# A change to a kernel

A Trainium2 kernel in raw Bass. Each change is traced through the code before it is run; then its result is given, and at the end why.

## The inputs

From the reference program:

~~~python
D_MODEL = 1024
BATCH = 1
SEQ = 256
DEPTH = 2
CHUNK = 64
Q_BLOCK = 128
N_A_LAYERS = DEPTH // 2
N_B_LAYERS = DEPTH - N_A_LAYERS
SSM_GROUP = 16
SSM_GROUPS = D_MODEL // SSM_GROUP
SSM_STATE = 64
DT_MIN = 0.001
DT_MAX = 0.1
N_HEADS = 16
QK_NOPE_DIM = 64
QK_ROPE_DIM = 32
V_HEAD_DIM = 64
Q_LORA_RANK = 256
KV_LORA_RANK = 256
ROPE_THETA = 10000.0
ATTN_SCALE = 1.0 / math.sqrt(QK_NOPE_DIM + QK_ROPE_DIM)
D_FF = ((8 * D_MODEL + 3 * 256 - 1) // (3 * 256)) * 256
EPS = 1e-6
HEAD_DIM = 64
MEM_LEN = 256
MEM_HEADS = 4
MEM_W = MEM_HEADS * HEAD_DIM
MIX_W = D_MODEL
BR_W = MIX_W - MEM_W
A_HEADS = BR_W // HEAD_DIM
B_HEADS = BR_W // (2 * HEAD_DIM)
LORA_W = 64
LORA_A = 64
N_A = DEPTH // 2
N_B = DEPTH - N_A
A_SHIFT = 3 * BR_W + LORA_W + LORA_A
A_IN = A_SHIFT + BR_W + 2 * MEM_W
B_IN = 2 * BR_W + 2 * MEM_W
NORM_EPS = 1e-6
LNX_EPS = 64e-5
_drawn_inputs = setup_inputs
def setup_inputs(seed=0):
    out = dict(first_inputs(seed))
    for name, value in second_inputs(seed + 1).items():
        if name != "x":
            out[name + "_2"] = value
    return out
def setup_inputs(seed=0):
    import zlib
    import numpy as np
    out = dict(_drawn_inputs(seed))
    spreads = {}
    factors = {'norm1_g': 7.839,
     'norm2_g': 2.709,
     's5_lam_re': 200.0,
     's5_b_glu': 8.0,
     'kv_ada_b': 3.423,
     'kv_norm_g': 8.0,
     'kv_a_norm_g': 8.0,
     'k_nope_norm_g': 8.0,
     'k_rope_norm_g': 8.0,
     'mla_q_norm_g': 8.0,
     'mla_q_nope_norm_g': 8.0,
     'mla_q_rope_norm_g': 8.0,
     'mem_norm_2': 8.0,
     'a_lnx_b_2': 22.008,
     'b_lam_k1_2': 25.53,
     'post_norm_2': 2.799,
     'a_w2_2': 8.0,
     'a_a0_2': 8.0,
     'a_a2_2': 3.308,
     'a_k_k_2': 8.0,
     'a_k_a_2': 8.0,
     'a_r_k_2': 2.908,
     'a_lnx_w_2': 8.0,
     'kv_norm_2': 8.0,
     'b_lam_q2_2': 2.921,
     'b_lam_k2_2': 32.109,
     'b_subln_2': 22.161}
    for name, (base, spread) in spreads.items():
        noise = np.random.default_rng([zlib.crc32(name.encode()), seed]).standard_normal(out[name].shape)
        drawn = base * np.exp(spread * noise) if base else spread * noise
        out[name] = __import__('jax').numpy.asarray(drawn.astype(out[name].dtype))
    for name, factor in factors.items():
        out[name] = (out[name] * factor).astype(out[name].dtype)
    return out
~~~

## The kernel

This version passes the check below. Parts that the changes do not touch are left out, as marked.

~~~python
from contextlib import ExitStack
import math
import numpy as np
import concourse.bass as bass
from concourse import mybir
F32 = mybir.dt.float32
I32 = mybir.dt.int32
ALU = mybir.AluOpType
ACT = mybir.ActivationFunctionType
AX_X = mybir.AxisListType.X
P = 128
T = 256
D = 1024
# ... lines 14 to 17 left out
G5, P5, N5 = 64, 16, 64
L5 = 8
C5 = T // L5
J5 = G5 // 2
BJ = 8
# ... lines 23 to 25 left out
RKV = RQ = 256
# ... lines 27 to 47 left out
EARLY = 24
# ... lines 49 to 63 left out
def shape_constants():
    p = np.arange(P)
    parts = {}
# ... lines 67 to 113 left out
CONST_AT, CONSTANTS = shape_constants()
CONST_KEEP = CONST_AT["same_chunk"][0]
# ... lines 116 to 136 left out
def blocks_kernel(nc, a, constants, out):
    ctx = ExitStack()
    with ctx:
        def sb(name, n):
            return ctx.enter_context(nc.sbuf_tensor(name, [P, n], F32))
        const_sb = sb("const_sb", CONST_KEEP)
# ... lines 143 to 147 left out
        xT = sb("xT", KC * T)
        hT = sb("hT", KC * T)
        sq = sb("sq", KC * T)
# ... lines 151 to 156 left out
        psum = ctx.enter_context(nc.psum_tensor("psum", [P, 8, 512], F32))
        sems = {}
        def done(name):
            if name not in sems:
                sems[name] = ctx.enter_context(nc.semaphore(name))
            return sems[name]
        filled = [done(f"bank{b}_filled") for b in range(8)]
        emptied = [done(f"bank{b}_emptied") for b in range(8)]
        panel_landed = [done(f"panel{i}_landed") for i in range(2 * RING)]
        ada_landed = [done(f"ada_panel{i}_landed") for i in range(ARING + RING)]
        POOLS = {"a": [0, 1, 2, 3], "b": [4, 5, 6, 7], "s": [0, 1, 2], "ada": [3], "late": [4, 5, 6], "gates": [7]}
        turns = dict.fromkeys(POOLS, 0)
        bank_uses = [0] * 8
# ... lines 170 to 174 left out
            def step(self):
                self.n += 1
                self.last = (done(self.name), self.n)
                return done(self.name), 1
            def signals(self, name):
                made[name] = made.get(name, 0) + 1
                self.last = (done(name), made[name])
                return done(name), 1
            def empties(self, key):
                b, n = use[key]
                self.last = (emptied[b], n)
                return emptied[b], 1
        def next_bank(key, pool="a"):
            b = POOLS[pool][turns[pool] % len(POOLS[pool])]
            turns[pool] += 1
            n = bank_uses[b]
            bank_uses[b] += 1
            use[key] = (b, n + 1)
            return emptied[b], n
        def fills(key):
            return filled[use[key][0]], 1
        def filled_at(key):
            b, n = use[key]
            return filled[b], n
        def emptied_at(key):
            b, n = use[key]
            return emptied[b], n
        def bank_of(key):
            return psum[:, use[key][0], :]
        def carve(base, n):
            return arena[:, base:base + n]
# ... lines 206 to 208 left out
        ident, ones, half = con("ident"), con("ones"), con("half")
        VEC_AT, VEC_N = vector_rows()
        VEC_LOADS = [sum(x[0] == i for x in VEC_AT.values()) for i in range(3)]
        def col(name, j):
            i, r, _ = VEC_AT[name]
            return vec[:, i * P + r + j:i * P + r + j + 1]
        def cols(name, j, k):
            i, r, _ = VEC_AT[name]
# ... lines 217 to 221 left out
        ADA_ORDER = [0, 1, 2, 3, 6, 4, 5]
        rstd = stat[:, 2 * T:3 * T]
        xT3 = xT[:, :].rearrange("p (k t) -> p k t", t=T)
        hT3 = hT[:, :].rearrange("p (k t) -> p k t", t=T)
        sq3 = sq[:, :].rearrange("p (k t) -> p k t", t=T)
        CA_N = J5 * L5 * P5
# ... lines 228 to 234 stand in the diff
        group_rep = carve(o + 3 * P + 64, 4 * P)[0:G5, :].rearrange("g (m n) -> g m n", n=P)
        o += 7 * P + 64
        const5 = carve(o, CONST_HIDDEN - CONST_KEEP)
        o += CONST_HIDDEN - CONST_KEEP
        grp = carve(o, 4 * G5).rearrange("p (m g) -> p m g", g=G5)
        gmod = carve(o + 4 * G5, 2 * G5).rearrange("p (m g) -> p m g", g=G5)
        o += 6 * G5
        assert o <= 3 * 2048, o
        c_half = carve(3 * 2048, 2 * J5 * 2 * P5).rearrange("p (i j r q) -> p i j r q", i=2, r=2, q=P5)
# ... lines 244 to 255 stand in the diff
        skip = acc[:, 1024:1024 + G5 * P5][0:P5, :]
        o += 4 * 1024
        spread8 = carve(o, P)
        o += P
        bb = carve(o, 2 * J5 * P5).rearrange("p (i j q) -> p i j q", i=2, q=P5)
        o += 2 * J5 * P5
        powr = carve(o, 9 * J5).rearrange("p (k j) -> p k j", j=J5)
        o += 9 * J5
        ss = carve(o, 24).rearrange("p (m s) -> p m s", s=L5)
        o += 24
        assert o <= ARENA, o
        ct = acc[:, 0:1024].rearrange("p (i j q) -> p i j q", i=2, q=P5)
        bt = acc[:, 1024:2048].rearrange("p (i j q) -> p i j q", i=2, q=P5)
        small = stat[:, 0:21 * J5].rearrange("p (m j) -> p m j", j=J5)
        powi = stat[:, 21 * J5:30 * J5].rearrange("p (k j) -> p k j", j=J5)
        step4 = small[:, 0:4, :].rearrange("p (e i) j -> p e i j", e=2)
        row_late = rows[:, :]
# ... lines 273 to 279 stand in the diff
            at, n = CONST_AT[name]
            return const5[:, at - CONST_KEEP:at - CONST_KEEP + n]
# ... lines 282 to 413 left out
        def memory(l):
# ... lines 415 to 417 left out
            def key(u):
                r, c, _ = head(u)
# ... lines 420 to 481 left out
        place, turn, before = [], [], []
        for i, (_, _, key) in enumerate(weights):
# ... lines 484 to 500 left out
        def _(eng):
            pe = Program("tensor")
            def mm(dst, w, x, first=True, last=True):
                return eng.matmul(dst, w, x, start=first, stop=last)
# ... lines 505 to 508 left out
            def vector_columns(i, pool):
                eng.wait_ge(done(f"vectors{i}_landed"), 16 * VEC_LOADS[i])
                eng.wait_ge(*next_bank(("vec", i), pool))
                eng.transpose(bank_of(("vec", i))[:, 0:VEC_N[i]], rows[0:VEC_N[i], i * P:(i + 1) * P],
                              ident[0:VEC_N[i], 0:VEC_N[i]]).then_inc(*fills(("vec", i)))
# ... lines 514 to 523 left out
            def coefficient_columns(m):
                rr = slice(2 * J5 * m, 2 * J5 * (m + 1))
                for h in range(2):
                    eng.wait_ge(*next_bank(("raw", m, h), "b"))
                    ps = bank_of(("raw", m, h)).rearrange("p (q x) -> p q x", x=2 * J5)
                    for q in range(P5 // 2):
                        at = P5 // 2 * h + q
                        if m == 0:
                            last = eng.transpose(ps[:, q, :], raw[rr, :].rearrange("x (n q) -> x n q", q=P5)[:, :, at],
                                                 ident[rr, rr])
                        else:
                            for r in range(2):
# ... lines 536 to 544 stand in the diff
                    slot, _ = ada_slot(i)
                    if i == 0:
                        eng.wait_ge(done("c_act_ready"), 1)
                    eng.wait_ge(*ada_here(i))
                    if k == 0:
                        eng.wait_ge(*next_bank(("row", blk), "ada"))
                    ps = bank_of(("row", blk))
                    for x in range(4):
                        last = mm(ps[32 * x:32 * x + 32, :], c_act[:, k:k + 1].to_broadcast([P, 32]),
                                  early_slots[slot][:, x * 512:(x + 1) * 512], k == 0, k == KC - 1)
                    last.then_inc(*(fills(("row", blk)) if k == KC - 1 else pe.signals("early_used")))
# ... lines 556 to 562 left out
            def ada_rows(blk, pool="a"):
                eng.wait_ge(done("ada_used"), KC * (blk - EARLY // KC + 1))
                eng.wait_ge(*next_bank(("row", blk), pool))
                ps = bank_of(("row", blk))
# ... lines 567 to 581 stand in the diff
                        eng.wait_ge(*emptied_at(("raw", 1, h)))
                key = ("kern", b // 2)
                if b % 2 == 0:
                    eng.wait_ge(*next_bank(key, "b"))
                for y in range(2):
                    for i in range(2):
                        for x in range(4):
                            jj = 4 * y + x
                            ps = bank_of(key)[32 * x:32 * x + 32, (2 * (b % 2) + y) * P:(2 * (b % 2) + y + 1) * P]
                            last = mm(ps, c_half[:, i, BJ * b + jj, :, :].rearrange("p r q -> p (r q)"),
                                      aB[b % 2][:, i, jj, :], i == 0, i == 1)
                last.then_inc(*(fills(key) if b % 2 else pe.signals("ab_taken")))
            def kernel_columns(i):
                eng.wait_ge(*emptied_at(("kern", i)))
                eng.wait_ge(done("skip_ready"), 1)
                eng.wait_ge(*next_bank(("kernT", i), "b"))
                ps = bank_of(("kernT", i))
# ... lines 599 to 638 stand in the diff
                ps = bank_of(("U", i)).rearrange("p (x n) -> p x n", n=P)
# ... lines 640 to 675 stand in the diff
            def own_inputs(kh, r):
                eng.wait_ge(*next_bank(("y5", kh, r), "b"))
                for x in range(4):
                    for k4 in range(4):
                        g = 32 * kh + 8 * k4 + 2 * x + r
# ... lines 681 to 697 stand in the diff
                        for k4 in (2 * (b % 2), 2 * (b % 2) + 1):
                            for r in range(2):
                                j, n5 = 16 * kh + 4 * k4 + x, slice(r * N5, (r + 1) * N5)
# ... lines 701 to 739 left out
            for i in range(2, 4):
# ... lines 741 to 751 stand in the diff
                for k in range(chunks):
                    eng.wait_ge(done(sig), count(k))
                    last = mm(ps[:, 0:T], ones, src[:, k, :], k == 0, k == chunks - 1)
# ... lines 755 to 1294 left out
        def _(sp):
# ... lines 1296 to 1303 left out
            def load_vectors(tiles):
                for name, (tile, r, n) in VEC_AT.items():
                    if tile in tiles:
                        src, width = vector_source(name)
                        sp.dma_start(rows[r:r + n, tile * P:tile * P + width], src)\
                          .then_inc(done(f"vectors{tile}_landed"), 16)
            for dst, src in ((lam_rows[:, 0, :], a["s5_lam_re"][0].rearrange("(j r) n -> j (r n)", r=2)),
                             (lam_rows[:, 1, :], a["s5_lam_im"][0].rearrange("(j r) n -> j (r n)", r=2)),
                             (lam_rows[:, 2, 0:2], a["s5_log_dt"][0].rearrange("(j r) -> j r", r=2))):
                sp.dma_start(dst, src).then_inc(done("poles_landed"), 16)
# ... lines 1314 to 1316 left out
            sp.wait_ge(done("rows_clear"), 1)
            load_vectors((0,))
            x4 = a["x"][0].rearrange("(c s) (k n) -> k c s n", s=L5, k=4)
            for k in range(4):
                sp.dma_start(xC_in[32 * k:32 * k + 32, :, :], x4[k]).then_inc(done("xc_landed"), 16)
            for m, x in enumerate(("s5_c_re", "s5_c_im")):
                sp.dma_start(raw[(2 + m) * J5:(3 + m) * J5, :], a[x][0].rearrange("(j r) q n -> j (r q n)", r=2))\
                  .then_inc(done("c_landed"), 16)
            groups = [a["norm1_g"][0], a["ada_b"][0, 0:D], a["ada_b"][0, D:2 * D], a["s5_d"][0]]
# ... lines 1326 to 1332 stand in the diff
                    if key[0] == "down":
                        sp.wait_ge(done("down_used"), (NDN - 1) * key[1] + key[2] + 1)
                    else:
                        sp.wait_ge(*filled_at(key))
                if place[i] >= RING:
                    key = weights[i][2]
                    sp.wait_ge(*filled_at(("gt", 3) if key[1] == 0 else ("s1", H1 - 1)))
# ... lines 1340 to 1348 stand in the diff
                load(i)
            for i in range(RING, len(weights)):
                load(i)
            for i in range(4):
                sp.wait_ge(done("result_ready"), i + 1)
                sp.dma_start(out[0][i // 2 * P:(i // 2 + 1) * P, i % 2 * 512:i % 2 * 512 + 512],
                             out_rows[:, i // 2, i % 2 * 512:i % 2 * 512 + 512]).then_inc(done("out_written"), 16)
            sp.wait_ge(done("out_written"), 16 * 4)
        @block.vector
        def _(eng):
            v = Program("vector")
            V = nc.vector
            def tt(dst, x, y, op):
                return V.tensor_tensor(dst, x, y, op)
# ... lines 1363 to 1367 left out
            def ada_panel():
# ... lines 1369 to 1378 left out
                else:
                    eng.wait_ge(done("ada_used"), i - EARLY)
                    stt(acc[:, :], w, c_act[:, k:k + 1], acc[:, :], ALU.mult, ALU.add).then_inc(*v.signals("ada_used"))
            def ada_bias(blk):
                to = ADA_ORDER[blk]
# ... lines 1384 to 1397 left out
            def square_half(n, h):
                eng.wait_ge(done("squares"), [0, 8, 12, 16][n] + 2 * h + 2)
                V.tensor_reduce(sq_half[h], sq3[:, 4 * h:4 * h + 4, :].rearrange("p k t -> p t k"), AX_X, ALU.add)\
# ... lines 1401 to 1406 stand in the diff
                    .then_inc(*v.empties(("vec", i)))
            eng.wait_ge(*filled_at("lam"))
# ... lines 1409 to 1417 left out
            V.reciprocal(small[:, 13, :], small[:, 12, :]).then_inc(*v.step())
            V.memset(powr[:, 0, :], 1.0).then_inc(*v.step())
            V.memset(powi[:, 0, :], 0.0).then_inc(*v.step())
# ... lines 1421 to 1444 left out
            tt(powr[:, 1, :], small[:, 9, :], small[:, 11, :], ALU.mult).then_inc(*v.step())
            tt(powi[:, 1, :], small[:, 9, :], small[:, 10, :], ALU.mult).then_inc(*v.step())
            eng.wait_ge(*v.last)
            ts(small[:, 14, :], powr[:, 1, :], -1.0, None, ALU.add).then_inc(*v.step())
            tt(small[:, 16, :], powi[:, 1, :], li, ALU.mult).then_inc(*v.step())
            tt(small[:, 17, :], powi[:, 1, :], lr, ALU.mult).then_inc(*v.step())
# ... lines 1451 to 1454 left out
            tt(small[:, 15, :], small[:, 15, :], small[:, 16, :], ALU.subtract).then_inc(*v.step())
# ... lines 1456 to 1459 left out
            for m in (1, 2, 4):
# ... lines 1461 to 1470 left out
                tt(powr[:, m + 1:2 * m + 1, :], q[0], q[1], ALU.subtract).then_inc(*v.step())
                tt(powi[:, m + 1:2 * m + 1, :], q[2], q[3], ALU.add).then_inc(*v.step())
            for h in range(2):
                eng.wait_ge(*emptied_at(("raw", 0, h)))
# ... lines 1475 to 1483 left out
            tt(bb[:, 1, :, :], q[2], q[3], ALU.subtract).then_inc(*v.signals("bb_ready"))
            def products(js, ks, x, y, op, dst, half):
                n = js.stop - js.start
                at = 2048 * half + 128 * (js.start % BJ)
                q = [tmp5[:, at + 1024 * m:at + 1024 * m + 128 * n].rearrange("p (j k q) -> p j k q", k=L5, q=P5)
                     for m in range(2)]
                for t, (pw, co) in zip(q, (x, y)):
                    tt(t, pw[:, ks, js].rearrange("p k j -> p j k").unsqueeze(3).to_broadcast([P, n, L5, P5]),
                       co[:, js, :].unsqueeze(2).to_broadcast([P, n, L5, P5]), ALU.mult).then_inc(*v.step())
                eng.wait_ge(*v.last)
                return V.tensor_tensor(dst, q[0], q[1], op)
# ... lines 1495 to 1501 stand in the diff
                dst = aB[b % 2].rearrange("p i j (k q) -> p i j k q", q=P5)
                if 0 in parts:
# ... lines 1504 to 1557 stand in the diff
            V.tensor_copy(st[:, 1, :, :], BU[:, 0, :, :]).then_inc(*v.step())
# ... lines 1559 to 1590 stand in the diff
            modulation(0, 0, 4, cols("norm2_g", 0, KC))
            key = ("gt", 3)
            eng.wait_ge(*filled_at(key))
            V.tensor_copy(hT[:, 4 * T:8 * T].rearrange("p (k c t) -> p t k c", c=C5, t=L5)[:, 4:8],
# ... lines 1595 to 1604 left out
            def inverse_root(key):
                eng.wait_ge(*emptied_at(key))
                V.reciprocal(rstd, stat[:, T:2 * T]).then_inc(*v.step())
# ... lines 1608 to 1640 left out
            def attend(at, steps=None):
                for u in steps or range(at.n + LAG + 1):
# ... lines 1643 to 1647 left out
                    if 1 <= u <= at.n:
                        w = u - 1
                        eng.wait_ge(*emptied_at(("s", at.name, w)))
                        V.reciprocal(at.soft[:, 2, w:w + 1], at.soft[:, 1, w:w + 1]).then_inc(*v.step())
# ... lines 1652 to 1905 left out
            for l in range(1, 6):
                for g in range(NU // 8):
# ... lines 1908 to 1911 left out
                    for key, x in pair:
                        b, _ = use[(key, l, g)]
# ... lines 1914 to 2037 left out
            V.reciprocal(rstd[0:HB], stat[0:HB, T:2 * T]).then_inc(*v.signals("sub_rstd"))
# ... lines 2039 to 2058 left out
            V.reciprocal(row_rms[:, 2, :], row_rms[:, 1, :]).then_inc(*v.step())
# ... lines 2060 to 2066 left out
        def _(eng):
            s = Program("scalar")
            def act(dst, x, f, **k):
                return eng.activation(dst, x, f, **k)
            eng.dma_start(const_sb[:, :], constants[:, 0:CONST_KEEP]).then_inc(done("const_landed"), 16)
            eng.dma_start(const5, constants[:, CONST_KEEP:CONST_HIDDEN]).then_inc(done("const5_landed"), 16)
# ... lines 2073 to 2087 left out
            for h in range(2):
# ... lines 2089 to 2091 left out
                for r in range(2):
                    n5 = slice(r * N5, (r + 1) * N5)
                    act(c_half[n5, :, :, r, qs], ps[n5], ACT.Copy).then_inc(*s.step())
# ... lines 2095 to 2101 stand in the diff
                .then_inc(*s.empties("xstat"))
            def take_row(blk, row):
                eng.wait_ge(*filled_at(("row", blk)))
                act(row, bank_of(("row", blk)), ACT.Copy).then_inc(*s.empties(("row", blk)))
            def take_columns(blk):
                eng.wait_ge(*filled_at(("ada", blk)))
# ... lines 2108 to 2128 stand in the diff
                act(toep[:, L5 - 1, i * 512:(i + 1) * 512], bank_of(("kernT", i)), ACT.Copy)\
                    .then_inc(*s.empties(("kernT", i)))
            def take_gelu(h):
                for r in range(2):
                    eng.wait_ge(*filled_at(("y5", h, r)))
                    ps = bank_of(("y5", h, r)).rearrange("p (x t q) -> p x t q", x=4, t=L5)
                    dst = gC[:, h].rearrange("p t (x r q) -> p x r t q", r=2, q=P5)[:, :, r]
                    act(dst, ps, ACT.Gelu_apprx_tanh).then_inc(*s.empties(("y5", h, r)))
            def take_gelu_columns(i):
                key, h = ("gt", i), i // 2
# ... lines 2139 to 2170 stand in the diff
                    .then_inc(*s.empties(("vec", i)))
            take_row(1, row_of[1])
# ... lines 2173 to 2227 left out
            def attend(at, steps=None):
                for u in steps or range(at.n + LAG):
                    if u < at.n:
# ... lines 2231 to 2234 left out
                        act(at.pslots[:, u % SLOTS, 0:at.keys(u)], bank_of(key)[:, 0:at.keys(u)], ACT.Exp,
                            bias=at.soft[:, 0, u:u + 1], accum_out=at.soft[:, 1, u:u + 1]).then_inc(*s.empties(key))
# ... lines 2237 to 2266 left out
            parts = [(("kva", b), 0, RKV, b) for b in range(2)] + [(("kva", b), RKV, RKV + DR, 2 + b) for b in range(2)]
# ... lines 2268 to 2339 left out
            for t in range(H1 + HEAD_LAG):
                if t < H1:
                    if t >= 4:
                        eng.wait_ge(*filled_at(("pt1", t - 4)))
                    for u, lo, hi in ((2 * t, 0, P), (2 * t + 1, P, 3 * P)):
                        eng.wait_ge(done("max_mla"), 2 * t + 2)
                        act(head_p[:, t % 4, lo:hi], bank_of(("s1", t))[:, lo:hi], ACT.Exp, bias=soft[:, 0, u:u + 1],
                            accum_out=soft[:, 1, u:u + 1]).then_inc(*(s.empties(("s1", t)) if lo else s.step()))
# ... lines 2348 to 2477 left out
            def diff_steps(steps):
                for u in steps:
# ... lines 2480 to 2485 left out
                    if LAG <= u < ND + LAG:
# ... lines 2487 to 2492 left out
                        act(tslots2[:, w % 4, 0:n], ps[:, 0:n], ACT.Copy).then_inc(*s.empties(("dpt", w)))
# ... lines 2494 to 2508 left out
            for i in range(3):
                two = slice(2 * i, 2 * i + 2)
                act(flat(o_sq[:, two, :]), flat(mixT[1][:, two, :]), ACT.Square).then_inc(*s.signals("o_squares"))
# ... lines 2512 to 2519 left out
            for i in range(4):
# ... lines 2521 to 2524 left out
                for b in range(2):
                    at = (2 * i + b) % 4 * 256
                    act(row_sq[:, at:at + 256], ps[:, b * 256:(b + 1) * 256], ACT.Square,
                        accum_out=row_ss[:, b, i:i + 1]).then_inc(*s.signals("row_squares"))
            eng.wait_ge(done("row_sums"), 1)
            act(row_rms[:, 1, :], row_rms[:, 0, :], ACT.Sqrt, bias=eps_column, scale=1.0 / D).then_inc(*s.signals("row_root"))
        @block.gpsimd
        def _(eng):
            g = Program("gpsimd")
            def ada_load(i):
                slot, turn_ = ada_slot(i)
                if turn_ > 1:
                    eng.wait_ge(*ada_taken(max(x for x in range(i) if ada_slot(x)[0] == slot)))
# ... lines 2538 to 2551 stand in the diff
            eng.dma_start(mem_nat, a["mem_2"][0].rearrange("(b p) d -> p b d", p=P)).then_inc(done("mem_landed"), 16)
            for l in range(2, 6):
# ... lines 2554 to 2558 left out
                at, _ = CONST_AT["levels_t"]
# ... lines 2560 to 2575 left out
~~~

## The check

Each version is built for the chip and then run in the instruction-level simulator with its race detector on. The run must end, and the outputs must be finite and agree with the reference within bounds. A version can fail by a data race, a semaphore race, a deadlock, NaN or inf, wrong values, a read of memory that it has not written, or a refusal by the build. The simulator fills memory that was never written with NaN and refuses most reads of bytes that still belong to an earlier tile.

## Change 1, to the kernel above

~~~diff
--- before.py
+++ after.py
@@ -228,7 +228,6 @@
         ca_re, ca_im = [carve(i * CA_N, CA_N).rearrange("p (j k q) -> p j k q", k=L5, q=P5) for i in range(2)]
         xC_in = carve(0, 2048).rearrange("p (s n) -> p s n", s=L5)
         xC = carve(2048, 2048).rearrange("p (g s q) -> p g s q", s=L5, q=P5)
-        kern = carve(3072, 1024).rearrange("p (x n) -> p x n", n=P)
         o = 2 * 2048
         lam_rows = carve(o, 3 * P)[0:J5, :].rearrange("j (m n) -> j m n", n=P)
         group_rows = carve(o + 3 * P, 4 * P5)[0:G5, :].rearrange("g (m n) -> g m n", n=P5)
@@ -244,12 +243,13 @@
         o = 2 * CA_N
         toep = carve(o, L5 * G5 * P5).rearrange("p (t n) -> p t n", t=L5)
         toep4 = carve(o, L5 * G5 * P5).rearrange("p (t g q) -> p t g q", t=L5, q=P5)
-        row0 = toep[:, L5 - 1, 0:512]
+        row0 = toep[:, L5 - 1, 512:1024]
         o += L5 * G5 * P5
         raw = carve(o + 3 * 2048, 2048)
         aB = [carve(o + i * 2048, 2048).rearrange("p (i j n) -> p i j n", i=2, n=P) for i in range(2)]
         gC = carve(o, 2048).rearrange("p (h t n) -> p h t n", h=2, t=L5)
-        wT = [carve(o + (2 + i) * 2048, 2048).rearrange("p (j i n) -> p j i n", i=2, n=P) for i in range(2)]
+        wT = [x.rearrange("p (j i n) -> p j i n", i=2, n=P)
+              for x in (carve(o + 2 * 2048, 2048), carve(o + 3 * 2048, 2048), carve(2048, 2048), carve(o + 2 * 2048, 2048))]
         st = carve(o + 2 * 2048, C5 * 64).rearrange("p (c i j) -> p c i j", i=2, j=J5)
         o += 4 * 2048
         tmp5 = carve(o, 4 * 1024)
@@ -273,7 +273,8 @@
         row_of = {0: row0, 1: row_late, 2: row_late}
         U = hT[:, :].rearrange("p (g c) -> p g c", c=C5)
         BU = sq[:, 2 * J5:].rearrange("p (c i j) -> p c i j", i=2, j=J5)
-        xN = sq[:, :].rearrange("p (b d) -> p b d", d=D)
+        kern = [x.rearrange("p (x n) -> p x n", n=P) for x in (sq[:, 0:512], carve(3 * 2048, 512))]
+        xT_out = xT[:, :].rearrange("p (k h c s) -> p h s k c", k=4, h=2, s=L5)
         early_slots = [aring[:, i * PANEL:(i + 1) * PANEL] for i in range(ARING)]
         early_slots += [ring[:, i * PANEL:(i + 1) * PANEL] for i in range(RING)]
         def con5(name):
@@ -536,9 +537,15 @@
                                 src = raw[rr, (r * P5 + at) * N5:(r * P5 + at + 1) * N5]
                                 last = mm(ps[r * N5:(r + 1) * N5, q, :], src, ident[rr, rr])
                     last.then_inc(*fills(("raw", m, h)))
+            def keep_warm(n, pool="a"):
+                b = POOLS[pool][turns[pool] % len(POOLS[pool])]
+                eng.wait_ge(emptied[b], bank_uses[b])
+                for _ in range(n):
+                    mm(psum[:, b, 0:T], ones, const_sb[:, 0:T])
             eng.wait_ge(done("b_landed"), 16 * 2)
             coefficient_columns(0)
             vector_columns(0, "s")
+            keep_warm(5, "s")
             def ada_panels(first, n):
                 for i in range(first, first + n):
                     blk, k = i // KC, i % KC
@@ -567,15 +574,14 @@
                 for x in range(4):
                     last = mm(ps[32 * x:32 * x + 32, :], ones[:, 0:32], acc[:, x * 512:(x + 1) * 512])
                 last.then_inc(*fills(("row", blk)))
-            def inputs(b):
-                eng.wait_ge(done("ab_ready"), 2 * (b + 1))
-                for i in range(2):
-                    for h in range(2):
-                        eng.wait_ge(*next_bank(("w", b, i, h), "s"))
-                        ps = bank_of(("w", b, i, h)).rearrange("p (j n) -> p j n", n=P)
-                        for j in range(4):
-                            last = eng.transpose(ps[:, j, :], aB[b % 2][:, i, 4 * h + j, :], ident)
-                        last.then_inc(*fills(("w", b, i, h)))
+            def inputs(b, i):
+                eng.wait_ge(done("ab_ready"), 2 * b + i + 1)
+                for h in range(2):
+                    eng.wait_ge(*next_bank(("w", b, i, h), "s"))
+                    ps = bank_of(("w", b, i, h)).rearrange("p (j n) -> p j n", n=P)
+                    for j in range(4):
+                        last = eng.transpose(ps[:, j, :], aB[b % 2][:, i, 4 * h + j, :], ident)
+                    last.then_inc(*fills(("w", b, i, h)))
             def kernel_rows(b):
                 if b == 0:
                     for h in range(2):
@@ -599,40 +605,51 @@
                 eng.matmul(ps, ident[0:P5, :], skip[:, i * 512:(i + 1) * 512], start=True, stop=False,
                            skip_group_check=True)
                 for x in range(4):
-                    last = eng.matmul(ps[:, x * P:(x + 1) * P], kern[:, 4 * i + x, :], ident, start=False, stop=True,
+                    last = eng.matmul(ps[:, x * P:(x + 1) * P], kern[i][:, x, :], ident, start=False, stop=True,
                                       skip_group_check=True)
                 last.then_inc(*fills(("kernT", i)))
             def chunk_inputs(b):
                 for i in range(2):
                     for h in range(2):
                         eng.wait_ge(*emptied_at(("w", b, i, h)))
-                eng.wait_ge(done("u_ready"), 1)
+                eng.wait_ge(done("u_ready"), b // 2 + 1)
                 eng.wait_ge(*next_bank(("bu", b), "s"))
                 ps = bank_of(("bu", b)).rearrange("p (j i c) -> p j i c", j=BJ, i=2)
                 for j in range(BJ):
                     for i in range(2):
                         for r in range(2):
-                            last = mm(ps[r * N5:(r + 1) * N5, j, i, :], wT[b % 2][:, j, i, r * N5:(r + 1) * N5],
+                            last = mm(ps[r * N5:(r + 1) * N5, j, i, :], wT[b][:, j, i, r * N5:(r + 1) * N5],
                                       U[:, 2 * (BJ * b + j) + r, :])
                 last.then_inc(*fills(("bu", b)))
             eng.wait_ge(done("c_landed"), 16 * 2)
             coefficient_columns(1)
             ada_panels(0, 2)
+            eng.wait_ge(done("xc_landed"), 16 * 4)
+            for h in range(2):
+                for y in range(2):
+                    key = ("xT", h, y)
+                    eng.wait_ge(*next_bank(key, "b"))
+                    ps = bank_of(key).rearrange("p (s n) -> p s n", n=P)
+                    for x in range(4):
+                        last = eng.transpose(ps[:, x, :], xC_in[:, 4 * y + x, h * P:(h + 1) * P], ident)
+                    last.then_inc(*fills(key))
+            ada_panels(2, 1)
+            inputs(0, 0)
+            eng.wait_ge(done("const5_landed"), 16)
+            eng.wait_ge(done("xc_squares"), 8)
+            eng.wait_ge(*next_bank("xstat", "s"))
+            mm(bank_of("xstat")[:, 0:L5], con5("same_chunk"), ss[:, 0, :]).then_inc(*fills("xstat"))
+            inputs(0, 1)
+            kernel_rows(0)
+            ada_panels(3, 1)
             eng.wait_ge(done("group_rows_ready"), 1)
             eng.wait_ge(*next_bank("grp", "s"))
             ps = bank_of("grp").rearrange("p (m g) -> p m g", g=G5)
             for m in range(4):
                 last = mm(ps[:, m, :], group_rep[:, m, :], ident[0:G5, 0:G5])
             last.then_inc(*fills("grp"))
-            ada_panels(2, 2)
-            eng.wait_ge(done("const5_landed"), 16)
-            eng.wait_ge(done("xc_squares"), 8)
-            eng.wait_ge(*next_bank("xstat", "s"))
-            mm(bank_of("xstat")[:, 0:L5], con5("same_chunk"), ss[:, 0, :]).then_inc(*fills("xstat"))
             ada_panels(4, 1)
-            inputs(0)
-            kernel_rows(0)
-            ada_panels(5, 1)
+            inputs(1, 0)
             eng.wait_ge(done("xc_scaled"), 8)
             for i in range(4):
                 eng.wait_ge(*next_bank(("U", i), "s"))
@@ -640,36 +657,33 @@
                 for x in range(4):
                     last = eng.transpose(ps[:, x, :], xC[:, 4 * i + x, :, :].rearrange("c s q -> c (s q)"), ident)
                 last.then_inc(*fills(("U", i)))
+            ada_panels(5, 1)
+            inputs(1, 1)
+            kernel_rows(1)
             ada_panels(6, 2)
             row_columns(0, row_of[0], "s")
-            inputs(1)
-            kernel_rows(1)
+            kernel_columns(0)
+            inputs(2, 0)
             eng.wait_ge(*emptied_at(("ada", 0)))
             eng.wait_ge(*next_bank("gmod", "ada"))
             mm(bank_of("gmod")[:, 0:P], con5("same_channel"), spread8).then_inc(*fills("gmod"))
-            eng.wait_ge(done("x_landed"), 16)
-            for i in range(4):
-                eng.wait_ge(*next_bank(("xT", i), "s"))
-                ps = bank_of(("xT", i)).rearrange("p (k b t) -> p k b t", k=2, b=2)
-                for k in range(2):
-                    for b in range(2):
-                        last = eng.transpose(ps[:, k, b, :], xN[:, b, (2 * i + k) * P:(2 * i + k + 1) * P], ident)
-                last.then_inc(*fills(("xT", i)))
-            ada_panels(8, 2)
+            ada_panels(8, 1)
+            inputs(2, 1)
+            kernel_rows(2)
+            ada_panels(9, 3)
             chunk_inputs(0)
+            inputs(3, 0)
             chunk_inputs(1)
-            inputs(2)
-            kernel_rows(2)
+            ada_panels(12, 1)
+            inputs(3, 1)
+            kernel_rows(3)
             chunk_inputs(2)
-            ada_panels(10, 1)
-            inputs(3)
-            kernel_rows(3)
+            kernel_columns(1)
             chunk_inputs(3)
-            kernel_columns(0)
-            kernel_columns(1)
+            ada_panels(13, 1)
             vector_columns(1, "s")
             vector_columns(2, "s")
-            ada_panels(11, 5)
+            ada_panels(14, 2)
             row_columns(1, row_of[1], "s")
             def y5_at(kh, r, k4, x):
                 return bank_of(("y5", kh, r))[32 * k4:32 * k4 + 32, x * P:(x + 1) * P]
@@ -681,17 +695,17 @@
                         eng.matmul(y5_at(kh, r, k4, x), U[:, g, :], toep4[:, :, g, :], start=x == 0, stop=False,
                                    skip_group_check=True)
             ada_panels(16, 4)
-            eng.wait_ge(done("toeplitz_clear"), 7)
-            eng.wait_ge(done("toeplitz_landed"), 16 * 7)
+            eng.wait_ge(done("toeplitz_clear"), L5 - 1)
             for i in range(2):
                 eng.wait_ge(*emptied_at(("kernT", i)))
-            for i in range(4):
-                own_inputs(i // 2, i % 2)
-            ada_panels(20, 4)
+                eng.wait_ge(done(f"toeplitz{i}_landed"), 16 * (L5 - 1))
+                for r in range(2):
+                    own_inputs(i, r)
+                ada_panels(20 + 2 * i, 2)
             row_columns(2, row_of[2], "s")
             def state_outputs(b):
                 eng.wait_ge(done("states_ready"), 1)
-                eng.wait_ge(done("ca_ready"), 2 * (b + 1) + (BJ - 2 if b else 0))
+                eng.wait_ge(done("ca_ready"), 2 * (b + 1))
                 kh = b // 2
                 for x in range(4):
                     for i, c in enumerate((ca_re, ca_im)):
@@ -741,11 +755,6 @@
                 eng.wait_ge(*emptied_at(("gt", i)))
             for i in range(4):
                 glu_part(i, glu_w[i][0], range(4, 8) if i < 3 else range(8))
-            def keep_warm(n, pool="a"):
-                b = POOLS[pool][turns[pool] % len(POOLS[pool])]
-                eng.wait_ge(emptied[b], bank_uses[b])
-                for _ in range(n):
-                    mm(psum[:, b, 0:T], ones, const_sb[:, 0:T])
             def mean_square(key, chunks, src, sig, count, pool="a"):
                 eng.wait_ge(*next_bank(key, pool))
                 ps = bank_of(key)
@@ -1326,7 +1335,6 @@
             for m, x in enumerate(groups):
                 sp.dma_start(group_rows[:, m, :], x.rearrange("(g q) -> g q", q=P5)).then_inc(done("groups_landed"), 16)
             load_vectors((1, 2))
-            sp.dma_start(xN, a["x"][0].rearrange("(b p) d -> p b d", p=P)).then_inc(done("x_landed"), 16)
             def load(i):
                 if before[i] is not None:
                     key = weights[before[i]][2]
@@ -1340,9 +1348,10 @@
                 sp.dma_start(slot(i), weights[i][0]).then_inc(panel_landed[place[i]], 16)
             for i in range(2):
                 sp.wait_ge(*emptied_at(("kernT", i)))
-            for t in range(L5 - 1):
-                n = P5 * (t + 1)
-                sp.dma_start(toep[P - n:P, t, :], toep[0:n, L5 - 1, :]).then_inc(done("toeplitz_landed"), 16)
+                for t in range(L5 - 1):
+                    n = P5 * (t + 1)
+                    sp.dma_start(toep[P - n:P, t, 512 * i:512 * i + 512], toep[0:n, L5 - 1, 512 * i:512 * i + 512])\
+                      .then_inc(done(f"toeplitz{i}_landed"), 16)
             for i in range(RING):
                 held = max(x for x in range(WIDE) if x % (ARING + RING) == ARING + i)
                 sp.wait_ge(*ada_taken(held))
@@ -1401,6 +1410,8 @@
                     .then_inc(*v.signals("square_halves"))
             V.memset(eps_column, EPS).then_inc(*v.step())
             V.memset(rows[:, :], 0.0).then_inc(*v.signals("rows_clear"))
+            for t in range(3):
+                V.memset(toep[0:P - P5 * (t + 1), t, :], 0.0).then_inc(*v.signals("toeplitz_clear"))
             def vector_columns(i):
                 eng.wait_ge(*filled_at(("vec", i)))
                 V.tensor_copy(vec[:, i * P:i * P + VEC_N[i]], bank_of(("vec", i))[:, 0:VEC_N[i]])\
@@ -1495,7 +1506,7 @@
             def input_powers(b, parts=(0, 1)):
                 if b == 2 and 0 in parts:
                     eng.wait_ge(done("ab_taken"), 1)
-                elif b == 3:
+                elif b == 3 and 0 in parts:
                     eng.wait_ge(*filled_at(("kern", 0)))
                 js, k8 = slice(b * BJ, (b + 1) * BJ), slice(0, L5)
                 b0, b1 = bb[:, 0], bb[:, 1]
@@ -1504,54 +1515,51 @@
                     products(js, k8, (powr, b0), (powi, b1), ALU.subtract, dst[:, 0], 0).then_inc(*v.signals("ab_ready"))
                 if 1 in parts:
                     products(js, k8, (powr, b1), (powi, b0), ALU.add, dst[:, 1], 1).then_inc(*v.signals("ab_ready"))
-            k9 = slice(1, L5 + 1)
-            c0, c1 = ct[:, 0], ct[:, 1]
-            def output_powers(b):
-                js = slice(b * BJ, (b + 1) * BJ)
-                products(js, k9, (powr, c0), (powi, c1), ALU.add, ca_re[:, js], 0).then_inc(*v.signals("ca_ready"))
-                products(js, k9, (powr, c1), (powi, c0), ALU.subtract, ca_im[:, js], 1).then_inc(*v.signals("ca_ready"))
+            eng.wait_ge(done("bb_ready"), 1)
+            input_powers(0)
             eng.wait_ge(done("groups_landed"), 16 * 4)
             for m in range(4):
                 V.tensor_copy(group_rep[:, m, :].rearrange("g (s q) -> g s q", q=P5),
                               group_rows[:, m, :].unsqueeze(1).to_broadcast([G5, L5, P5]))\
                     .then_inc(*(v.signals("group_rows_ready") if m == 3 else v.step()))
-            eng.wait_ge(done("bb_ready"), 1)
-            input_powers(0)
+            eng.wait_ge(*emptied_at("xstat"))
+            V.reciprocal(ss[:, 0, :], ss[:, 2, :]).then_inc(*v.signals("xc_rstd"))
+            input_powers(1)
             eng.wait_ge(*filled_at("grp"))
             ps = bank_of("grp").rearrange("p (m g) -> p m g", g=G5)
             V.tensor_copy(grp, ps[:, 0:4, :]).then_inc(*v.empties("grp"))
             eng.wait_ge(*v.last)
             tt(skip.rearrange("q (g p) -> q g p", p=P5), grp[0:P5, 3, :].unsqueeze(2).to_broadcast([P5, G5, P5]),
                ident[0:P5, 0:P5].unsqueeze(1).to_broadcast([P5, G5, P5]), ALU.mult).then_inc(*v.signals("skip_ready"))
-            eng.wait_ge(*emptied_at("xstat"))
-            V.reciprocal(ss[:, 0, :], ss[:, 2, :]).then_inc(*v.signals("xc_rstd"))
-            input_powers(1)
-            input_powers(2, (0,))
+            input_powers(2)
             eng.wait_ge(*filled_at(("ada", 0)))
             tt(spread8.rearrange("p (y x g) -> p y x g", y=4, x=4),
                ada_picked(0).unsqueeze(3).to_broadcast([P, 4, 4, 8]),
                con5("group8").unsqueeze(1).unsqueeze(1).to_broadcast([P, 4, 4, 8]), ALU.mult)\
                 .then_inc(*v.empties(("ada", 0)))
-            input_powers(2, (1,))
+            input_powers(3, (0,))
             eng.wait_ge(*filled_at("gmod"))
             tt(gmod, bank_of("gmod")[:, 0:P].rearrange("p (m g) -> p m g", g=G5), grp[:, 1:3, :], ALU.add)\
                 .then_inc(*v.empties("gmod"))
             eng.wait_ge(*v.last)
             stt(gmod[:, 1, :], gmod[:, 1, :], 1.0, grp[:, 0, :], ALU.add, ALU.mult).then_inc(*v.step())
+            def modulate(h):
+                gs = slice(G5 // 2 * h, G5 // 2 * (h + 1))
+                eng.wait_ge(*v.last)
+                tt(U[:, gs], U[:, gs], gmod[:, 1, gs].unsqueeze(2).to_broadcast([P, G5 // 2, C5]), ALU.mult)\
+                    .then_inc(*v.step())
+                eng.wait_ge(*v.last)
+                tt(U[:, gs], U[:, gs], gmod[:, 0, gs].unsqueeze(2).to_broadcast([P, G5 // 2, C5]), ALU.add)\
+                    .then_inc(*v.signals("u_ready"))
             for i in range(4):
                 eng.wait_ge(*emptied_at(("U", i)))
-            eng.wait_ge(*v.last)
-            tt(U, U, gmod[:, 1, :].unsqueeze(2).to_broadcast([P, G5, C5]), ALU.mult).then_inc(*v.step())
-            eng.wait_ge(*v.last)
-            tt(U, U, gmod[:, 0, :].unsqueeze(2).to_broadcast([P, G5, C5]), ALU.add).then_inc(*v.signals("u_ready"))
-            input_powers(3)
+            modulate(0)
+            input_powers(3, (1,))
+            modulate(1)
             V.tensor_copy(step4[:, 0, 0, :], powr[:, L5, :]).then_inc(*v.step())
             ts(step4[:, 0, 1, :], powi[:, L5, :], -1.0, None, ALU.mult).then_inc(*v.step())
             V.tensor_copy(step4[:, 1, 0, :], powi[:, L5, :]).then_inc(*v.step())
             V.tensor_copy(step4[:, 1, 1, :], powr[:, L5, :]).then_inc(*v.step())
-            for h in range(2):
-                eng.wait_ge(*emptied_at(("raw", 1, h)))
-            output_powers(0)
             for b in range(NB5):
                 eng.wait_ge(*emptied_at(("bu", b)))
             V.memset(st[:, 0, :, :], 0.0).then_inc(*v.step())
@@ -1559,32 +1567,14 @@
             rows5 = sq[:, :].rearrange("p (c n) -> p c n", n=2 * J5)
             for c in range(1, C5 - 1):
                 stepped = v.last
-                u = c - 1
-                js = slice(BJ + 2 * (u // 6), BJ + 2 * (u // 6) + 2)
-                x, y, op, dst = (((powr, c0), (powi, c1), ALU.add, ca_re[:, js]) if u % 6 < 3 else
-                                 ((powr, c1), (powi, c0), ALU.subtract, ca_im[:, js]))
-                q = [tmp5[:, 2048 * (u // 3 % 2) + 1024 * m:2048 * (u // 3 % 2) + 1024 * m + 256]
-                     .rearrange("p (j k q) -> p j k q", k=L5, q=P5) for m in range(2)]
                 eng.wait_ge(*stepped)
                 tt(rows5[:, c - 1:c + 1, :].rearrange("p i (e j) -> p e i j", j=J5), step4,
                    st[:, c, :, :].unsqueeze(1).to_broadcast([P, 2, 2, J5]), ALU.mult).then_inc(*v.step())
                 turned5 = v.last
-                if u < 6 * BJ // 2:
-                    if u % 3 < 2:
-                        pw, co = (x, y)[u % 3]
-                        tt(q[u % 3], pw[:, k9, js].rearrange("p k j -> p j k").unsqueeze(3).to_broadcast([P, 2, L5, P5]),
-                           co[:, js, :].unsqueeze(2).to_broadcast([P, 2, L5, P5]), ALU.mult).then_inc(*v.step())
-                    else:
-                        tt(dst, q[0], q[1], op).then_inc(*v.signals("ca_ready"))
                 eng.wait_ge(*turned5)
                 V.tensor_reduce(st[:, c + 1, :, :].rearrange("p i j -> p (i j)"),
                                 rows5[:, c - 1:c + 2, :].rearrange("p i n -> p n i"), AX_X, ALU.add)\
                     .then_inc(*(v.signals("states_ready") if c == C5 - 2 else v.step()))
-            for i in range(2):
-                eng.wait_ge(*filled_at(("kern", i)))
-                eng.wait_ge(*filled_at(("kernT", i)))
-            output_powers(2)
-            output_powers(3)
             ada_bias(1)
             ada_bias(2)
             eng.wait_ge(*v.last)
@@ -2095,7 +2085,7 @@
                 act(ct[:, :, :, qs], ps, ACT.Copy).then_inc(*s.empties(key))
             eng.wait_ge(done("xc_landed"), 16 * 4)
             for t in range(L5):
-                act(xT[:, t * T:(t + 1) * T], xC_in[:, t, :], ACT.Square, accum_out=ss[:, 0, t:t + 1])\
+                act(sq[:, t * T:(t + 1) * T], xC_in[:, t, :], ACT.Square, accum_out=ss[:, 0, t:t + 1])\
                     .then_inc(*s.signals("xc_squares"))
             eng.wait_ge(*filled_at("xstat"))
             act(ss[:, 2, :], bank_of("xstat")[:, 0:L5], ACT.Sqrt, bias=eps_column, scale=1.0 / D)\
@@ -2108,21 +2098,25 @@
                 to = ADA_ORDER[blk]
                 act(ada[:, to * 16:to * 16 + 16].rearrange("p (y x) -> p y x", x=4), ada_picked(blk), ACT.Copy)\
                     .then_inc(*s.empties(("ada", blk)))
-            def take_inputs(b):
-                for i in range(2):
-                    for h in range(2):
-                        eng.wait_ge(*filled_at(("w", b, i, h)))
-                        if b > 1 and i == 0 and h == 0:
-                            eng.wait_ge(*filled_at(("bu", b - 2)))
-                        act(wT[b % 2][:, 4 * h:4 * h + 4, i, :], bank_of(("w", b, i, h)).rearrange("p (j n) -> p j n", n=P),
-                            ACT.Copy).then_inc(*s.empties(("w", b, i, h)))
+            def take_inputs(b, i):
+                for h in range(2):
+                    eng.wait_ge(*filled_at(("w", b, i, h)))
+                    if b == 3 and i == 0 and h == 0:
+                        eng.wait_ge(*filled_at(("bu", 0)))
+                    act(wT[b][:, 4 * h:4 * h + 4, i, :], bank_of(("w", b, i, h)).rearrange("p (j n) -> p j n", n=P),
+                        ACT.Copy).then_inc(*s.empties(("w", b, i, h)))
+            def take_x(h, y):
+                key = ("xT", h, y)
+                eng.wait_ge(*filled_at(key))
+                act(xT_out[:, h, 4 * y:4 * y + 4], bank_of(key).rearrange("p (s k c) -> p s k c", s=4, k=4), ACT.Copy)\
+                    .then_inc(*s.empties(key))
             def take_chunks(b):
                 eng.wait_ge(*filled_at(("bu", b)))
                 ps = bank_of(("bu", b)).rearrange("p (j i c) -> p c i j", j=BJ, i=2)
                 act(BU[:, :, :, b * BJ:(b + 1) * BJ], ps[:, 0:C5 - 1], ACT.Copy).then_inc(*s.empties(("bu", b)))
             def take_kernel(i):
                 eng.wait_ge(*filled_at(("kern", i)))
-                act(kern[:, 4 * i:4 * i + 4, :].rearrange("p x n -> p (x n)"), bank_of(("kern", i)), ACT.Copy)\
+                act(kern[i].rearrange("p x n -> p (x n)"), bank_of(("kern", i)), ACT.Copy)\
                     .then_inc(*s.empties(("kern", i)))
             def take_kernel_columns(i):
                 eng.wait_ge(*filled_at(("kernT", i)))
@@ -2139,32 +2133,36 @@
                 eng.wait_ge(*filled_at(key))
                 act(hT[:, 4 * h * T:4 * (h + 1) * T].rearrange("p (k c t) -> p t k c", c=C5, t=L5)[:, 4 * (i % 2):4 * (i % 2) + 4],
                     bank_of(key).rearrange("p (t k c) -> p t k c", t=4, k=4), ACT.Copy).then_inc(*s.empties(key))
-            take_inputs(0)
+            take_x(0, 0)
+            for i in range(2):
+                take_inputs(0, i)
             eng.wait_ge(done("xc_rstd"), 1)
             for t in range(L5):
                 act(xC[:, :, L5 - 1 - t, :], xC_in[:, t, :].rearrange("c (g q) -> c g q", q=P5), ACT.Identity,
                     scale=ss[:, 0, t:t + 1]).then_inc(*s.signals("xc_scaled"))
+            take_inputs(1, 0)
             U_out = hT[:, :].rearrange("p (k g c) -> p g k c", k=4, c=C5)
             for i in range(4):
                 eng.wait_ge(*filled_at(("U", i)))
                 ps = bank_of(("U", i)).rearrange("p (x k c) -> p x k c", x=4, k=4)
                 act(U_out[:, 4 * i:4 * i + 4], ps, ACT.Copy).then_inc(*s.empties(("U", i)))
+            take_inputs(1, 1)
+            take_kernel(0)
+            take_x(0, 1)
             take_row(0, row_of[0])
-            take_inputs(1)
-            take_kernel(0)
-            for i in range(4):
-                eng.wait_ge(*filled_at(("xT", i)))
-                ps = bank_of(("xT", i))
-                act(xT[:, i * 512:(i + 1) * 512], ps, ACT.Copy).then_inc(*s.empties(("xT", i)))
+            take_x(1, 0)
+            take_kernel_columns(0)
+            take_inputs(2, 0)
+            take_x(1, 1)
+            take_inputs(2, 1)
             take_chunks(0)
+            take_inputs(3, 0)
             take_chunks(1)
-            take_inputs(2)
+            take_inputs(3, 1)
+            take_kernel(1)
             take_chunks(2)
-            take_inputs(3)
+            take_kernel_columns(1)
             take_chunks(3)
-            take_kernel(1)
-            take_kernel_columns(0)
-            take_kernel_columns(1)
             for i in (1, 2):
                 eng.wait_ge(*filled_at(("vec", i)))
                 act(vec[:, i * P:i * P + VEC_N[i]], bank_of(("vec", i))[:, 0:VEC_N[i]], ACT.Copy)\
@@ -2538,14 +2536,50 @@
                 eng.dma_start(early_slots[slot], ada_source[i]).then_inc(ada_landed[slot], 16)
             G = nc.gpsimd
             G.memset(c_half, 0.0).then_inc(*g.signals("halves_clear"))
+            for t in range(3, L5 - 1):
+                G.memset(toep[0:P - P5 * (t + 1), t, :], 0.0).then_inc(*g.signals("toeplitz_clear"))
             eng.wait_ge(done("b_landed"), 16 * 2)
-            for i in range(10):
+            for i in range(14):
                 ada_load(i)
-            eng.wait_ge(done("xc_rstd"), 1)
-            for t in range(L5 - 1):
-                G.memset(toep[0:P - P5 * (t + 1), t, :], 0.0).then_inc(*g.signals("toeplitz_clear"))
-            for i in range(10, EARLY):
+            def output_powers(b, i, temp):
+                js, k9 = slice(b * BJ, (b + 1) * BJ), slice(1, L5 + 1)
+                dst = (ca_re, ca_im)[i][:, js]
+                temp = temp.rearrange("p (j k q) -> p j k q", k=L5, q=P5)
+                if g.last:
+                    eng.wait_ge(*g.last)
+                for to, pw, co in ((dst, powr, ct[:, i]), (temp, powi, ct[:, 1 - i])):
+                    G.tensor_tensor(to, pw[:, k9, js].rearrange("p k j -> p j k").unsqueeze(3).to_broadcast([P, BJ, L5, P5]),
+                                    co[:, js, :].unsqueeze(2).to_broadcast([P, BJ, L5, P5]), ALU.mult).then_inc(*g.step())
+                eng.wait_ge(*g.last)
+                G.tensor_tensor(dst, dst, temp, (ALU.add, ALU.subtract)[i]).then_inc(*g.signals("ca_ready"))
+            ahead, behind = sq[:, 1024:2048], tmp5[:, 0:1024]
+            for h in range(2):
+                eng.wait_ge(*emptied_at(("raw", 1, h)))
+            eng.wait_ge(done("xc_squares"), 8)
+            eng.wait_ge(*filled_at("xstat"))
+            eng.wait_ge(*filled_at("grp"))
+            output_powers(0, 1, ahead)
+            ada_load(14)
+            ada_load(15)
+            eng.wait_ge(done("xc_scaled"), 8)
+            for h in range(2):
+                for y in range(2):
+                    eng.wait_ge(*filled_at(("xT", h, y)))
+            output_powers(0, 0, ahead)
+            ada_load(16)
+            output_powers(1, 0, ahead)
+            for i in range(17, 22):
                 ada_load(i)
+            eng.wait_ge(done("u_ready"), 2)
+            output_powers(1, 1, behind)
+            ada_load(22)
+            eng.wait_ge(*filled_at(("bu", 2)))
+            output_powers(2, 0, behind)
+            ada_load(23)
+            eng.wait_ge(*filled_at(("kernT", 1)))
+            output_powers(2, 1, behind)
+            for i in range(2):
+                output_powers(3, i, behind)
             for i in range(EARLY, len(ada_source)):
                 ada_load(i)
             eng.wait_ge(done("ada_used"), len(ada_source) - EARLY)
~~~

### Trace

1. Hunks in order.
 - Arena views: `kern` leaves `carve(3072, 1024)`. It becomes `sq[:, 0:512]` and `carve(3*2048, 512)`. `row0` moves to columns 512:1024 of `toep[:, 7]`. `wT` has four entries. `xN` goes, `xT_out` comes.
 - PE: `keep_warm` moves up. `inputs(b, i)` is split. `chunk_inputs` uses `wT[b]` and `u_ready >= b // 2 + 1`. New `("xT", h, y)` transposes read `xC_in`. The order of panels, `inputs`, `kernel_rows` and `kernel_columns` changes. The Toeplitz wait is split per half, and the `ca_ready` count becomes `2 * (b + 1)`.
 - SP: the `xN` load is dropped. Toeplitz DMAs are split by half.
 - Vector: three `toep` memsets; `output_powers` removed, also from the scan; `modulate(h)` added.
 - Scalar: squares go to `sq`; `take_inputs(b, i)`, `take_x`, new order.
 - GpSimd: four `toep` memsets, and `output_powers(b, i, temp)` with temporaries `ahead = sq[:, 1024:2048]` and `behind = tmp5[:, 0:1024]`.

2. Arena numbers. `CA_N = 32*8*16 = 4096`, so `ca_re` is 0:4096 and `ca_im` 4096:8192. `xC_in` is 0:2048, `xC` and `wT[2]` are 2048:4096, `c_half` is 6144:8192, `kern[1]` is 6144:6656. `toep` is 8192:16384, `aB` 16384:20480, `wT[0]`, `wT[3]` and `st` 20480, `wT[1]` and `raw` 22528.

3. Do the Pool destinations hit live data?
 - (0,1) writes 4096:5120: `lam_rows`, `group_rows`, `group_rep`, and 64 columns of `same_chunk`, which starts at 5056. Waits on `filled_at("xstat")` and `filled_at("grp")` follow their PE reads.
 - (0,0) and (1,0) write 0:2048, `xC_in`. Closed by `xc_scaled >= 8` and the four `filled_at(("xT", h, y))`.
 - (1,1) writes 5120:6144: the rest of const5, `grp`, `gmod`. `u_ready >= 2` follows both `modulate` calls, the last readers.
 - (2,0) writes 2048:3072, part of `wT[2]`. Closed by `filled_at(("bu", 2))`.
 - (2,1) writes 6144:7168, `c_half` and `kern[1]`. Closed by `filled_at(("kernT", 1))`; the (3,i) writes come later on Pool.

4. Are the Pool sources written? `ct` is behind `emptied_at(("raw", 1, h))`. `powr` and `powi` come from Vector; `filled_at("xstat")` comes after PE waited `ab_ready >= 1` in `inputs(0, 0)`, which follows those powers. Ordered. All operands are SBUF, so no PSUM rule is broken on Pool. The in-place `dst, dst, temp` follows `eng.wait_ge(*g.last)`, the wait the Trainium skill asks for between dependent Pool instructions on different cores, and a safe one within a core too.

5. `toeplitz_clear` now has two incrementing engines: Vector 3, Pool 4. `made` is filled in trace order, so Pool's last value is 7. PE waits for `L5 - 1 = 7`, which only all seven reach. The first `g.last` wait is also 7, with the same meaning.

6. Slots of `wT`. `wT[3]` shares 20480 with `wT[0]`: `take_inputs(3, 0)` waits `filled_at(("bu", 0))`, after the only reads. `wT[1]` overlays `raw`: the ("w",1,0,0) fill follows both `coefficient_columns` on PE, whose matmuls complete in order. `wT[2]` overlays `xC`: `take_inputs(2, 0)` comes after ACT waited on all four `U` fills.

7. Is there a cycle? Pool "b" after the four raw uses: xT takes 4,5,6,7; kern 0 takes 4, kernT 0 takes 5, kern 1 takes 6, kernT 1 takes 7. ACT frees them in order: `take_x(0,0)`, `take_kernel(0)`, `take_x(0,1)`, `take_x(1,0)`, `take_kernel_columns(0)`. PE reaches `kernel_columns(0)` before it needs bank 6. For the "s" banks, PE's `chunk_inputs(0)`, `inputs(3,0)`, `chunk_inputs(1)` match ACT's `take_chunks(0)`, `take_inputs(3, 0)`, `take_chunks(1)`. Vector's `input_powers(3, (0,))` needs kern 0, filled by `kernel_rows(1)`, earlier on PE. No cycle shows.

8. Toeplitz halves: the i = 0 DMAs read `toep[0:n, 7, 0:512]` after kernT 0 is emptied, while `row0` occupies 512:1024, read by PE `row_columns(0)` before `kernel_columns(1)`. ACT rewrites those columns only after the kernT 1 fill. Closed.

9. `sq` has several tenants. ACT squares write 0:2048; Pool waits `xc_squares >= 8`. `kern[0]` is 0:512, apart from `ahead` at 1024:2048. `BU = sq[:, 2 * J5:]`, so it covers 64:2048, in 31 rows of 64. `take_chunks(0)` writes `BU[:, :, :, 0:8]` for c = 0..30. At c = 0 it writes columns 64:72 and 96:104; at c = 15, 1024:1032 and 1056:1064; at c = 30, 1984:1992 and 2016:2024. Rows c = 15..30 lie inside `ahead`.
 Against `kern[0]`: `take_kernel_columns(0)` precedes on ACT and waited for the PE fill, so that read is over.

10. What orders `take_chunks(0)` after Pool's `output_powers(0, 1, ahead)`, `(0, 0, ahead)` and `(1, 0, ahead)`? ACT waits only `filled_at(("bu", 0))`. PE's `chunk_inputs(0)` waits `emptied_at(("w", 0, i, h))` (ACT), `u_ready >= 1` (Vector), and its "s" bank. Candidates for a Pool link:
 - Panels: PE has by then called `ada_panels` through 11 (`ada_panels(9, 3)`). Pool issues `for i in range(14): ada_load(i)` before any `output_powers`, so those landings say nothing about the products. Loads 14, 15, 16 and 17 are issued after some of the products, yet PE meets panel 12 only after `chunk_inputs(1)` and panel 14 after `chunk_inputs(3)`.
 - `u_ready`: `modulate(0)` follows `emptied_at(("U", i))`, `gmod`, and `input_powers(3, (0,))`, which waits `filled_at(("kern", 0))`. None is incremented by Pool's products.
 - `ca_ready`: the printed waiter is `state_outputs`, much later.
 - `toeplitz_clear` and `halves_clear` come from memsets before the products.

11. The reverse order? Pool before (1,0) waits `xc_scaled`, the xT fills and `g.last`; nothing on BU. `ada_load(16)` may wait for an earlier panel to be taken, which is not an ACT write of BU. So the pair is unordered both ways: Pool writes and reads `sq[:, 1024:2048]` as `temp` while ACT may write BU there. `take_chunks(1)` has the same exposure.

12. Could left-out lines supply it? `take_chunks`, `chunk_inputs`, `modulate` and the calls between are printed whole; only the bodies of `row_columns` and `products` neighbours are partly unseen, and none is shown consuming `ca_ready`.

13. `behind` against Vector's `tmp5`: `u_ready >= 2` comes after `input_powers(3, (1,))`. Closed, and by contrast it shows the sort of wait missing on the `ahead` side.

14. Weighing: deadlock, stale operands and destinations close on printed lines. The `ahead`/BU overlap does not. Three Pool products of three 1024-element operations each make overlap in time plausible too, and a detector that works by ordering would report it whatever the timing. Wrong values could follow, but the race is met first. The forecast is a data race on `sq` between GpSimd and ScalarE.

Verdict before the run: it fails with a data race (chance of passing: 20 in 100).

### Result

The version failed with a data race.

~~~text
RaceCondition: Single-core race (core 0)
WRITE(sq) without proper synchronization with prior op WRITE(sq) which is Pool instruction #31, but this WRITE is only synchronized with Pool instructions through #5.
Prior Instruction I-8688 :  PL TensorTensor out=[dt.float32@sq_set+1024:[[2048, 128], [1, 1024]]] in=[dt.float32@stat_set+704:[[1024, 128], [1, 8], [32, 8], [0, 16]], dt.float32@acc_set+512:[[2048, 128], [16, 8], [0, 8], [1, 16]]] op=AluOpType.mult  update:S[gpsimd_step]++1
Current Instruction I-7659 : ACT Activation wait:S[bank0_filled]>=8 out=[dt.float32@sq_set+64:[[2048, 128], [32, 62], [1, 8]]] in=[dt.float32@psum_set:[[4096, 128], [1, 31], [32, 2], [64, 8]], 0, 1, 0] func=ActivationFunctionType.Copy  update:S[bank0_emptied]++1
~~~

## Trying a fix

Steps 9 to 11 found it: the ACT write at `sq_set+64`, under `bank0_filled>=8`, is `take_chunks(0)`; Pool instruction #31 writes `ahead` at `sq_set+1024`. ACT is synchronized only through Pool #5. It needs `ca_ready >= 3`, the end of `output_powers(1, 0, ahead)`, which also covers later chunks.

~~~diff
--- before.py
+++ after.py
@@ -2156,4 +2156,5 @@
             take_x(1, 1)
             take_inputs(2, 1)
+            eng.wait_ge(done("ca_ready"), 3)
             take_chunks(0)
             take_inputs(3, 0)
~~~

Only Pool raises `ca_ready`, and its third product is the last with `ahead`; later increments follow it through `g.last`. All ACT work that Pool needs by then comes before `take_chunks(0)` on ACT. The new risk is a cycle through `ada_load(16)`, whose slot should wait only for a panel up to 11, which PE takes before `chunk_inputs(0)`; the slot count is left out. Another hidden race on a reused region weighs more. Chance of passing: 80 in 100.

The patched version passed the check.

The run confirms that `ca_ready >= 3` before `take_chunks(0)` ends the reported race without a deadlock in the simulator; the patched version was not run on a chip. The patch cures the fault: later chunks follow the same wait on ScalarE. It gives up the overlap of `take_chunks(0)`, and the ScalarE work behind it, with the first three Pool products. The forecast guessed at the left-out slot count; the run shows no cycle there.

## Why change 1 failed

The rule, from the message, is that a write must be ordered after an earlier write of the same bytes. Each Pool product also reads its temporary back in its last operation, and the write must be ordered after that read too. In the passing kernel these products ran on Vector with temporaries in `tmp5`, so none of them touched `sq`.

A chip would be exposed too: the Trainium skill's architecture page calls unsynchronised concurrent access to one memory a real hazard. No run here shows corrupted values.

The trace in hindsight. Steps 9 to 11 decided it: rows 15 to 30 inside `ahead`, and no wait from ACT back to Pool.

Step 12 is false in "only the bodies of `row_columns` and `products` neighbours are partly unseen": `ada_slot` and `ada_here`, called in the panels between, are not printed at all. The conclusion there rested on unseen lines; the message settles it.

Step 14 is false in saying that deadlock closes on printed lines: `ada_load` waits through `ada_slot` and `ada_taken`, which are not printed, and step 7 did not follow those waits. The patched version supports steps 5 and 7: the shared `toeplitz_clear` and the new bank order remain in it and pass in the simulator.

To carry over. When work moves to another engine with a scratch area borrowed from a buffer that a different engine later fills, look for an order from the scratch's last use to that fill, by the later writer's own wait or through a chain of waits, as well as the waits that precede the first use.
